# A change to a kernel

A Trainium2 kernel in Tile. Each change is traced through the code before it is run; then its result is given, and at the end why.

## The inputs

From the reference program:

~~~python
D_MODEL = 1024
BATCH = 1
SEQ = 1024
DEPTH = 1
CHUNK = 64
D_MIX = D_MODEL
GLA_W = D_MIX // 2
GLA_HEADS = 4
GLA_DV = GLA_W // GLA_HEADS
GLA_DK = GLA_DV // 2
GLA_QK_W = GLA_HEADS * GLA_DK
GLA_GATE_RANK = 16
GLA_GATE_TAU = 16.0
HGRN_W = D_MIX // 4
HGRN_HEADS = 4
HGRN_DV = HGRN_W // HGRN_HEADS
HGRN_DK = 64
HGRN_QK_W = HGRN_HEADS * HGRN_DK
SB_W = D_MIX - GLA_W - HGRN_W
SB_HEADS = 4
SB_DH = SB_W // SB_HEADS
SB_BLOCK = 128
IN_WIDTHS = (GLA_QK_W, GLA_QK_W, GLA_W, GLA_GATE_RANK, GLA_W,
             HGRN_QK_W, HGRN_QK_W, HGRN_W, HGRN_W,
             SB_W, SB_W, SB_W, SB_W)
D_IN = sum(IN_WIDTHS)
EPS = 1e-6
ROPE_THETA = 500000.0
Q_BLOCK = 128
A_HEADS = 8
A_KV_HEADS = 2
A_HEAD_DIM = 64
A_ROT_DIM = A_HEAD_DIM // 4
IDX_HEADS = 8
IDX_DIM = 64
IDX_ROT_DIM = IDX_DIM // 4
INDEX_TOPK_MAX = 256
B_HEADS = 8
B_Q_RANK = 256
B_KV_RANK = 128
B_NOPE_DIM = 64
B_ROPE_DIM = 32
B_V_DIM = 64
D_FF = 2816
CONV_WIDTH = 3
A_Q_W = A_HEADS * A_HEAD_DIM
def setup_inputs(seed=0):
    out = dict(first_inputs(seed))
    for name, value in second_inputs(seed + 1).items():
        if name != "x":
            out[name + "_2"] = value
    return out
def setup_inputs(seed=0):
    import zlib
    import numpy as np
    out = dict(_drawn_inputs(seed))
    spreads = {}
    factors = {'b_ada': 2.772,
     'b_gla_gate': 5.941,
     'gla_norm_w': 2.953,
     'hgrn_norm_w': 3.839,
     'norm_mix_g_2': 6.475,
     'idx_k_norm_g_2': 8.0,
     'q_a_norm_g_2': 8.0,
     'kv_a_norm_g_2': 8.0,
     'norm_ffn_g_2': 3.757,
     'conv_b_2': 7.852,
     'norm_final_g_2': 2.847}
    for name, (base, spread) in spreads.items():
        noise = np.random.default_rng([zlib.crc32(name.encode()), seed]).standard_normal(out[name].shape)
        drawn = base * np.exp(spread * noise) if base else spread * noise
        out[name] = __import__('jax').numpy.asarray(drawn.astype(out[name].dtype))
    for name, factor in factors.items():
        out[name] = (out[name] * factor).astype(out[name].dtype)
    return out
~~~

## The kernel

This version passes the check below. Parts that the changes do not touch are left out, as marked.

~~~python
import numpy as np
import concourse.bass as bass
import concourse.tile as tile
from concourse import mybir
F32 = mybir.dt.float32
F32R = mybir.dt.float32r
BF16 = mybir.dt.bfloat16
I32 = mybir.dt.int32
U8 = mybir.dt.uint8
AF = mybir.ActivationFunctionType
OP = mybir.AluOpType
PSUM = bass.MemoryType.PSUM
P = 128
T = 1024
D = 1024
NT = T // P
KT = D // P
# ... lines 18 to 25 stand in the diff
    ROFF[_n] = NROW
    NROW += _w
def f_unit(w, cols):
    k = w.shape[0] // P
    a = w[:, cols].reshape(k, P, len(cols)).transpose(1, 0, 2)
    return np.ascontiguousarray(a).reshape(P, 1024)
# ... lines 32 to 39 left out
def ar(a, b):
    return list(range(a, b))
DN_GROUPS = [(0, 4), (4, 8), (8, 12), (12, 16), (16, 20), (20, 22)]
def pack(inp):
    f32 = np.float32
    units, names = [], {}
    def add(name, us):
        names[name] = len(units)
        units.extend(us)
# ... lines 49 to 59 stand in the diff
    add("wo1", t_units(wo, ar(512, 1024)))
    w2 = inp["w_in_2"][0]
    off = np.cumsum([0, 512, 128, 128, 512, 64, 8, 256, 128, 32, 1024, 1024])
    aq, ak, av, iq, ik, iw, cq, ckv, kr, gA, gB = off[:11]
    w2p = np.concatenate([w2, np.zeros((D, 24), f32)], axis=1)
# ... lines 65 to 68 left out
    for nm, b in (("gB", gB), ("gA", gA)):
# ... lines 70 to 77 left out
        for nm in ("b", "a"):
# ... lines 79 to 103 left out
    g2 = np.zeros((P, 256), f32)
    for s in range(4):
        g2[32 * s:32 * s + 16] = inp["w_gla_gate2"][0]
    out["g2"] = g2
# ... lines 108 to 116 stand in the diff
    lv = np.zeros((P, 7, 64), f32)
    for li, m in enumerate(LEVELS):
        s = np.arange(P)[:, None]
        j = np.arange(64)[None, :]
# ... lines 121 to 129 left out
class K:
    def __init__(self, tc, a, out, names, dbg=None, stop=None, fast=True, general=True):
        self.fast, self.general = fast, general
        self.tc, self.nc, self.a, self.out, self.names = tc, tc.nc, a, out, names
        self.dbg = dbg or {}
        self.stop = stop
        self.n = 0
        self.ph = "init"
    def nm(self, s="t"):
        self.n += 1
        return f"{self.ph}_{s}{self.n}"
    def ps(self):
        return self.psp.tile([P, 512], F32, tag="mm", name=self.nm("ps"))
    def pg(self):
        return self.psg.tile([P, 512], F32, tag="g", name=self.nm("pg"))
    def po(self):
        return self.pso.tile([P, 512], F32, tag="o", name=self.nm("po"))
    def ps2(self):
        return self.psb.tile([P, 1024], F32, tag="big", name=self.nm("pb"))
    def t4(self, dt=F32, tag="qkb"):
        return self.tp.tile([P, 1024], dt, tag=tag, name=self.nm(tag), bufs=self.bufs[tag])
    def t8(self, tag="w8"):
# ... lines 152 to 163 stand in the diff
        nc.gpsimd.tensor_tensor(l, raw, h, op=OP.subtract)
        return h, l
    def proj_f(self, wu, evac):
        nc = self.nc
        self.ph = "F"
        wh, wl = wu
        for h in range(2):
            pp = self.ps()
            for k in range(KT):
                ks = slice(k * P, k * P + P)
                nc.tensor.matmul(pp, wh[:, ks], self.hh[h][:, k], start=(k == 0), stop=False)
                nc.tensor.matmul(pp, wh[:, ks], self.hl[h][:, k], start=False, stop=False)
                nc.tensor.matmul(pp, wl[:, ks], self.hh[h][:, k], start=False, stop=(k == KT - 1))
            evac(h, pp)
    def proj_t(self, wus, n, t, po):
        nc = self.nc
        kk = 1024 // n
        hh, hl = self.hh[t // 4], self.hl[t // 4]
        ts = slice((t % 4) * P, (t % 4) * P + P)
        for k in range(KT):
            wh, wl = wus[k // kk]
            cs = slice((k % kk) * n, (k % kk) * n + n)
            nc.tensor.matmul(po, hh[:, k, ts], wh[:, cs], start=(k == 0), stop=False)
            nc.tensor.matmul(po, hh[:, k, ts], wl[:, cs], start=False, stop=False)
            nc.tensor.matmul(po, hl[:, k, ts], wh[:, cs], start=False, stop=(k == KT - 1))
    def hT(self, name):
        return [self.hp.tile([P, KT, 512], F32R, tag="hT", name=self.nm(name), bufs=4) for i in range(2)]
    def expln(self, after=None):
        pl = self.nc.scalar.preload_act_table_set("natural_log_exp_and_others")
        if after is not None:
            self.tc.add_manual_dep(pl.ins, after.ins.name,
                                   mybir.DependencyInfo(mybir.DependencyClass.NoSync, mybir.DependencyReason.DATA),
                                   reason="table after its other use")
    def silu(self, out, in_):
        self.expln(self.nc.scalar.activation(out, in_, AF.Silu))
    def setup(self):
        nc, a = self.nc, self.a
        kp = self.kp
        self.ident = kp.tile([P, P], F32, name="ident")
        nc.sync.dma_start(self.ident, a["k_id"])
        self.idb = kp.tile([P, P], BF16, name="idb")
        nc.vector.tensor_copy(self.idb, self.ident)
        self.ones = kp.tile([P, P], F32, name="ones")
# ... lines 207 to 212 stand in the diff
    def sorted_flag(self):
        nc = self.nc
        self.flag = self.kp.tile([1, 1], I32, name="flag")
        with self.tc.tile_pool(name="fp", bufs=1) as kp:
            pr = kp.tile([1, NT, P], I32, name="fpos")
# ... lines 218 to 220 left out
            mx, mn, ok = [kp.tile([1, NT], F32, name=n) for n in ("fmx", "fmn", "fok")]
# ... lines 222 to 226 left out
    def row_bc(self, name, pool, tag=None):
        w = dict(ROWS)[name]
        t = pool.tile([P, w], F32, name=self.nm("row"))
        r = self.a["rows"]
        self.nc.sync.dma_start(t, bass.AP(tensor=r.tensor, offset=ROFF[name], ap=[[0, P], [1, w]]))
        return t
    def rstd(self, ss, n):
        nc = self.nc
        w = ss.shape[1]
        nc.gpsimd.tensor_scalar(ss, ss, 1.0 / n, EPS, op0=OP.mult, op1=OP.add)
        nc.gpsimd.tensor_tensor(ss, ss, self.nhalf[:, :w], op=OP.pow)
        return ss
    def split(self, src, h, l):
        self.nc.scalar.copy(h, src)
        self.nc.vector.tensor_tensor(l, src, h, op=OP.subtract)
    def block1_h(self):
        nc, a, tc = self.nc, self.a, self.tc
        self.hh, self.hl = self.hT("hh"), self.hT("hl")
        cT = self.kp.tile([P, KT], F32, name="cT")
        nc.sync.dma_start(cT, a["cT"])
# ... lines 247 to 267 stand in the diff
        for k in range(KT):
            ck = cT[:, k:k + 1].to_broadcast([P, 32])
            for j in range(2):
                w = self.t4(tag="tmp")
                nc.sync.dma_start(w, a["wada"][k, j])
                for u in range(2):
# ... lines 274 to 280 stand in the diff
            nc.tensor.transpose(pc[:, j * P:(j + 1) * P], ra[:, j * P:(j + 1) * P], self.ident)
        ada = self.kp.tile([P, 16], F32, name="ada")
        nc.vector.tensor_tensor(ada.rearrange("p (s j) -> p j s", s=4), pc.rearrange("p (j s r) -> p j s r", j=4, s=4)[:, :, :, 0],
                                self.cols[:, C_BADA:C_BADA + 16].rearrange("p (s j) -> p j s", s=4), op=OP.add)
        nc.vector.tensor_scalar(ada[:, 8:16], ada[:, 8:16], 1.0, None, op0=OP.add)
        for k in range(KT):
            hn = self.t4(tag="tmp")
            nc.vector.scalar_tensor_tensor(hn, xT[k], ada[:, 8 + k:9 + k], rb, op0=OP.mult, op1=OP.mult)
            for h in range(2):
                hs = slice(h * 512, (h + 1) * 512)
                nc.scalar.activation(self.hh[h][:, k], hn[:, hs], AF.Identity, bias=ada[:, k:k + 1])
                nc.vector.scalar_tensor_tensor(self.hl[h][:, k], hn[:, hs], ada[:, k:k + 1], self.hh[h][:, k],
                                               op0=OP.add, op1=OP.subtract)
    def ada_gate(self):
        nc = self.nc
# ... lines 296 to 316 stand in the diff
        nc.sync.dma_start(lv[:, :448], a["k_lv"])
        nc.sync.dma_start(lv[:, 448:448 + P], a["k_neg"])
        self.lv = bp.tile([P, 7 * 64], U8, name="lv")
        nc.vector.tensor_copy(self.lv, lv[:, :448])
        self.neg = bp.tile([P, P], BF16, name="neg")
        nc.vector.tensor_copy(self.neg, lv[:, 448:448 + P])
        self.rs = bp.tile([P, T], U8, name="rs")
        nc.vector.memset(self.rs, 1)
        nc.vector.memset(self.rs.rearrange("p (c j) -> p c j", c=NT)[:, :, 0], 0)
        self.QB = [bp.tile([P, 1024], F32, name=f"QB{i}") for i in range(2)]
        for b in self.QB:
            nc.gpsimd.memset(b, 0.0)
# ... lines 329 to 336 stand in the diff
            d = dst[:, h * 512:(h + 1) * 512]
            if scale is None:
                nc.scalar.copy(d, p)
            else:
                nc.scalar.mul(d, p, scale)
        return ev
    def block1_proj(self):
        nc, a, bp = self.nc, self.a, self.bp
# ... lines 345 to 352 left out
        for h in range(2):
            pl = self.ps()
# ... lines 355 to 364 left out
        self.la = [self.t4(), self.t4()]
        for i in range(2):
            z, ls = self.la[i], self.t4(tag="tmp")
            for h in range(2):
                hs = slice(h * 512, (h + 1) * 512)
# ... lines 370 to 378 left out
    def v_proj(self, name, dst):
        us = [self.wget(self.names[name] + j) for j in range(2)]
        for t in range(NT):
            if t % 2 == 0:
                po = self.ps()
# ... lines 384 to 392 stand in the diff
        pd = self.pg()
        for c in range(NT):
# ... lines 395 to 404 stand in the diff
        nc.vector.tensor_tensor(qe, qe, q, op=OP.mult)
        kd = self.t4(tag="tmp")
        nc.vector.tensor_tensor(c8(kd), b3[:, :, P - 1:P].to_broadcast([P, NT, P]), b3, op=OP.subtract)
        nc.scalar.activation(kd, kd, AF.Exp, scale=sc)
        nc.gpsimd.tensor_tensor(kd, kd, k, op=OP.mult)
        eb = self.col(8, "eb")
        nc.scalar.activation(eb, b3[:, :, P - 1], AF.Exp, scale=sc)
        kdT = self.t4(tag="tmp")
# ... lines 413 to 418 left out
        S = self.t4(tag="tmp")[:, :NT * dv].rearrange("p (c d) -> p c d", c=NT)
        for c in range(NT - 1):
            pu = self.po()
            for h in range(2):
                nc.tensor.matmul(pu[64 * h:64 * h + 64, :dv], kdT[:, c * P + 64 * h:c * P + 64 * h + 64],
                                 v[:, c, h * dv:(h + 1) * dv], start=True, stop=True)
            if c == 0:
# ... lines 426 to 522 stand in the diff
        f = self.t4()
        ls = self.t4(tag="tmp")
        lbc = self.lbc[i]
        k = self.t4()
        def ev(h, p):
            hs = slice(h * 512, (h + 1) * 512)
            nc.scalar.activation(ls[:, hs], p, AF.Abs)
            nc.vector.tensor_scalar(f[:, hs], p, 0.0, None, op0=OP.min)
            nc.vector.tensor_scalar(k[:, hs], p, 0.0, None, op0=OP.max)
        self.proj_f(self.wget(N[f"fb{i}"]), ev)
        nc.scalar.activation(ls, ls, AF.Exp, scale=-1.0)
        nc.scalar.activation(ls, ls, AF.Ln, bias=1.0)
# ... lines 535 to 541 left out
        nc.scalar.activation(e, e, AF.Ln, scale=lbc[:, 0:1], bias=lbc[:, 1:2])
# ... lines 543 to 562 left out
    def stick_breaking(self, prep, outs):
        nc = self.nc
        items = []
# ... lines 566 to 568 left out
        state, live, todo = {}, {}, []
# ... lines 570 to 636 left out
    def block1(self):
        nc, tc, N = self.nc, self.tc, self.names
        self.hgrn_lb()
        def fproj(name, scale=None, tag="qkb"):
            d = self.t4(tag=tag)
            self.proj_f(self.wget(N[name]), self.evac_f(d, scale))
            return d
        def vtile(name):
            self.ph = "v"
# ... lines 646 to 653 stand in the diff
                for h in range(2):
                    nc.gpsimd.memset(qs[h][64 * (1 - h):64 * (1 - h) + 64], 0.0)
                def ev(hf, p):
                    for h in range(2):
                        nc.scalar.mul(qs[h][64 * h:64 * h + 64, hf * 512:(hf + 1) * 512], p[64 * h:64 * h + 64], 0.125)
                self.proj_f(self.wget(N[f"qc{i}"]), ev)
            yield query
# ... lines 661 to 697 stand in the diff
        return self.dp.tile(shape, dt, name=self.nm(name))
    def mix_T(self):
# ... lines 700 to 718 stand in the diff
        for k in range(n):
            nc.tensor.transpose(pt[:, k * P:(k + 1) * P], src[:, k * P:(k + 1) * P], self.ident)
# ... lines 721 to 739 stand in the diff
                for k in range(KT):
                    wh, wl = us[k // 2]
                    cs = slice((k % 2) * 512, (k % 2) * 512 + 512)
                    a, b = mh[t // 4][:, k, ts], ml[t // 4][:, k, ts]
                    nc.tensor.matmul(po, a, wh[:, cs], start=(k == 0), stop=False)
# ... lines 745 to 751 stand in the diff
        nc = self.nc
        ss = self.col(1, "rms")
        junk = self.tq.tile([P, 1024], BF16, tag="jk", name=self.nm("junk"), bufs=1)
        nc.scalar.activation(junk[:, :x.shape[1]], x, AF.Square, accum_out=ss)
        return self.rstd(ss, n)
    def to_h(self, x, row, hh, hl, t):
        nc = self.nc
        r = self.rms_col(x)
        hn = self.g4()
        nc.vector.scalar_tensor_tensor(hn, x, r, row, op0=OP.mult, op1=OP.mult)
        ts = slice((t % 4) * P, (t % 4 + 1) * P)
        self.transpose_split(hn, KT, hh[t // 4][:, :, ts], hl[t // 4][:, :, ts])
# ... lines 764 to 771 stand in the diff
            x = self.g4()
            nc.sync.dma_start(x, a["x"][t * P:(t + 1) * P])
            xs.append(x)
        self.x2d = self.dram([NT, P, D], "x2d")
        h2 = [self.slot16(f"h2{i}", F32R, "hT2").rearrange("p (k t) -> p k t", k=KT) for i in range(2)]
        nh, nl = [h2[0], None], [h2[1], None]
        def after(t):
            if t == 4:
                nh[1] = self.hp.tile([P, KT, 512], F32R, tag="hT", name="nh1", bufs=4)
                nl[1] = self.hp.tile([P, KT, 512], F32R, tag="hT", name="nl1", bufs=4)
            self.ph = "x2"
            r = self.rms_col(xs[t])
# ... lines 784 to 790 stand in the diff
        gm = self.row_g4("mix")
        self.hh, self.hl = [[self.slot16("rl", F32R, tag).rearrange("p (k t) -> p k t", k=KT) for tag in ("hT2", "hT")]
# ... lines 793 to 798 left out
    def row_g4(self, name):
        t = self.g4()
        r = self.a["rows"]
        w = dict(ROWS)[name]
        self.nc.sync.dma_start(t[:, :w], bass.AP(tensor=r.tensor, offset=ROFF[name], ap=[[0, P], [1, w]]))
        return t[:, :w]
# ... lines 805 to 807 left out
        nc.vector.tensor_scalar(t, src, 16, None, op0=OP.arith_shift_right)
        nc.vector.tensor_copy(hi, t)
        nc.vector.tensor_scalar(hi, hi, 65536.0, None, op0=OP.mult)
        nc.vector.tensor_scalar(t, src, 0xFFFF, None, op0=OP.bitwise_and)
        nc.vector.tensor_copy(lo, t)
        return hi, lo
    def rope_setup(self):
        nc, a, kp = self.nc, self.a, self.kp2
        self.ph = "rope"
# ... lines 817 to 822 left out
        self.pch, self.pcl = self.halves(pc, lambda dt: kp.tile([P, NT], dt, name=self.nm("ph")))
# ... lines 824 to 834 left out
        self.cc, self.ss = {}, {}
        for r, o in ((8, 0), (16, 8)):
            cc = kp.tile([P, NT, 2, r], F32, name=self.nm("cc"))
            ss = kp.tile([P, NT, 2, r], F32, name=self.nm("ss"))
# ... lines 839 to 848 left out
        eng.tensor_tensor(v(u), x, bc(self.cc[r]), op=OP.mult)
        for j in range(2):
            eng.tensor_tensor(h2(v(w), j), h2(x, 1 - j), h2(bc(self.ss[r]), j), op=OP.mult)
        eng.tensor_tensor(x, v(u), v(w), op=OP.add)
    def causal_bias(self):
        nc, kp = self.nc, self.kp2
        t = self.g4(I32)
        nc.sync.dma_start(t, bass.AP(tensor=self.a["posr"].tensor, offset=0, ap=[[0, P], [1, T]]))
# ... lines 857 to 870 left out
        return self.tq.tile([P, T], BF16, tag="mb", name=self.nm("mb"), bufs=self.bufs["mb"])
# ... lines 872 to 891 left out
        kp = self.kp2
# ... lines 893 to 897 left out
        for nm, sh in (("ckvd", [128]), ("cqd", [256]), ("akvd", [256]), ("aqd", [8, 2, 64]), ("qBd", [8, 96]),
                       ("kBd", [8, 96]), ("vBd", [512])):
            setattr(self, nm, self.dram([NT, P] + sh, nm))
        iks = self.g4(F32R)
        us = self.chunk("c1", 256)
# ... lines 903 to 922 left out
        self.sc = [self.hp.tile([P, 4, T], F32, tag="hT", name=self.nm("isc"), bufs=4) for i in range(2)]
        us = self.chunk("c2", 512)
# ... lines 925 to 964 left out
        us = self.chunk("c3", 512)
# ... lines 966 to 976 left out
        us = self.chunk("c4", 512)
# ... lines 978 to 986 left out
        self.gd = {}
        for nm in ("gB", "gA"):
            for i in range(8):
                d = self.dram([P, 1024], f"{nm}{i}d")
                def ev(h, p):
                    g = self.tq.tile([P, 512], F32, tag="s3", name=self.nm("g3"), bufs=2)
                    nc.scalar.copy(g, p)
                    nc.sync.dma_start(d[:, h * 512:(h + 1) * 512], g)
# ... lines 995 to 997 left out
        nc, kp = self.nc, self.kp2
        self.ph = "topk"
# ... lines 1000 to 1042 left out
        items = [(pair, t, h) for pair in range(4 * len(jobs)) for t in range(NT) for h in range(2)]
        states, live = {}, {}
# ... lines 1045 to 1252 left out
    def branches(self):
        nc = self.nc
        self.ph = "br"
        o = {}
        for nm, src in (("b", self.oB), ("a", self.oA)):
# ... lines 1258 to 1264 left out
        mh, ml = self.hT("gh"), self.hT("gl")
        for i in range(KT):
# ... lines 1267 to 1273 left out
            for h in range(2):
                hs = slice(h * 512, (h + 1) * 512)
# ... lines 1276 to 1288 left out
        self.mhl = (mh, ml)
    def block2_out(self):
        nc = self.nc
        mh, ml = self.mhl
        gf = self.row_g4("ffn")
        xs = []
# ... lines 1295 to 1300 left out
        def after(t):
            if t == 4:
                nh[1] = self.hp.tile([P, KT, 512], F32R, tag="hT", name=self.nm("fh1"), bufs=4)
# ... lines 1304 to 1310 stand in the diff
        nc = self.nc
        self.ph = "ffn"
        ws = [self.slot16(f"ws{i}") for i in range(2)]
# ... lines 1314 to 1343 left out
        def down(j):
            for c in range(2):
                wh, wl = self.wget(self.names[f"dn{j}_{c}"])
                self.ph = "dn"
                for t in range(NT):
                    po = self.ps()
                    ts = slice(t * P, (t + 1) * P)
                    for k in range(2):
                        hi, lo = act[2 * j + k]
                        cs = slice(k * 512, (k + 1) * 512)
# ... lines 1354 to 1365 left out
        self.ph = "fin"
# ... lines 1367 to 1371 left out
    def block2(self, causal):
        self.causal = causal
        pool = self.tc.tile_pool
        with pool(name=self.nm("kp2"), bufs=1, reuse_waits="tile") as self.kp2:
            self.bufs = {"g4": 7 if causal else 6, "mb": 2, "r": 2}
            with pool(name=self.nm("tq2"), bufs=1, reuse_waits="tile") as self.tq:
# ... lines 1378 to 1387 left out
            with pool(name=self.nm("tq3"), bufs=1, reuse_waits="tile") as self.tq:
# ... lines 1389 to 1394 left out
        self.bufs = {"g4": 4}
        with pool(name=self.nm("tq4"), bufs=1, reuse_waits="tile") as self.tq:
            self.branches()
        self.bufs = {"g4": 8}
        with pool(name=self.nm("tq5"), bufs=1, reuse_waits="tile") as self.tq:
            self.block2_out()
            self.ffn()
    def build(self):
        tc = self.tc
        pool = tc.tile_pool
        with pool(name="kp", bufs=1) as self.kp, pool(name="cp", bufs=3) as self.cp, \
                pool(name="psp", bufs=2, space=PSUM) as self.psp, pool(name="psb", bufs=2, space=PSUM) as self.psb, \
                pool(name="psg", bufs=1, space=PSUM) as self.psg, pool(name="pso", bufs=1, space=PSUM) as self.pso, \
# ... lines 1408 to 1419 stand in the diff
                self.bufs = {"g4": 15}
                with pool(name="tq1", bufs=1, reuse_waits="tile") as self.tq:
# ... lines 1422 to 1427 left out
            with tc.If(self.nc.values_load(self.flag, min_val=0, max_val=1) == 0):
                with pool(name="h2q", bufs=2, reuse_waits="tile") as self.h2p:
                    self.bufs = {"g4": 8}
                    with pool(name="tq0", bufs=1, reuse_waits="tile") as self.tq:
# ... lines 1432 to 1445 left out
~~~

## The check

Each version is built for the chip and then run in the instruction-level simulator with its race detector on. The run must end, and the outputs must be finite and agree with the reference within bounds. A version can fail by a data race, a semaphore race, a deadlock, NaN or inf, wrong values, a read of memory that it has not written, or a refusal by the build. The simulator fills memory that was never written with NaN and refuses most reads of bytes that still belong to an earlier tile. Tile gives a tile its slot at its first write; tiles of one tag take their slots in the order in which the code first writes them, while other ready work may be reordered; a deadlock over slots is found when the kernel is built.

## Change 1, to the kernel above

~~~diff
--- before.py
+++ after.py
@@ -18,8 +18,8 @@
 EPS = 1e-6
 BIG = float(np.float32(np.array(1e30, mybir.dt.np(BF16))))
 LEVELS = (64, 32, 16, 8, 4, 2, 1)
-C_BADA, C_GLAB, C_LB, C_CW, C_CB, NCOL = 0, 24, 26, 28, 28 + 132, 28 + 132 + 44
-ROWS = (("gla_norm", 128), ("hgrn_norm", 64), ("final1", 1024), ("mix", 1024), ("idxk", 64),
+C_BADA, C_GLAB, C_LB, C_CW, C_CB, C_NW, NCOL = 0, 24, 26, 28, 28 + 132, 28 + 132 + 44, 28 + 132 + 44 + 2
+ROWS = (("final1", 1024), ("mix", 1024), ("idxk", 64),
         ("qa", 256), ("kva", 128), ("ffn", 1024), ("final2", 1024), ("bgate", 1024))
 ROFF, NROW = {}, 0
 for _n, _w in ROWS:
@@ -49,11 +49,12 @@
     w1 = inp["w_in"][0]
     o = np.cumsum([0, 256, 256, 512, 16, 512, 256, 256, 256, 256, 256, 256, 256, 256])
     qa, ka, va, lra, ga, qb, fb, ib, gb, qc, kc, vc, gc = o[:13]
-    for nm, b in (("qa", qa), ("ka", ka), ("qb", qb), ("fb", fb), ("qc", qc), ("kc", kc), ("gc", gc)):
+    for nm, b in (("qa", qa), ("ka", ka), ("qb", qb), ("fb", fb), ("qc", qc), ("kc", kc), ("gc", gc), ("gb", gb)):
         for i in range(2):
             add(f"{nm}{i}", [f_unit(w1, ar(b + i * 128, b + i * 128 + 128))])
-    for nm, b in (("va0", va), ("va1", va + 256), ("ib", ib), ("vc", vc), ("ga0", ga), ("ga1", ga + 256),
-                  ("gb", gb)):
+    for i in range(4):
+        add(f"ga{i}", [f_unit(w1, ar(ga + i * 128, ga + i * 128 + 128))])
+    for nm, b in (("va0", va), ("va1", va + 256), ("ib", ib), ("vc", vc)):
         add(nm, t_units(w1, ar(b, b + 256)))
     wo = inp["w_out"][0]
     add("wo0", t_units(wo, ar(0, 512)))
@@ -108,9 +109,10 @@
     out["cols"] = np.ascontiguousarray(np.concatenate([
         inp["b_ada"][0].reshape(24, P).T, inp["b_gla_gate"][0].reshape(2, P).T,
         inp["hgrn_lb_logits"][0].reshape(2, P).T,
-        inp["conv_w_2"][0].reshape(3 * 44, P).T, inp["conv_b_2"][0].reshape(44, P).T], axis=1))
+        inp["conv_w_2"][0].reshape(3 * 44, P).T, inp["conv_b_2"][0].reshape(44, P).T,
+        inp["gla_norm_w"][0][:, None], np.tile(inp["hgrn_norm_w"][0], 2)[:, None]], axis=1))
     out["rows"] = np.concatenate([
-        inp["gla_norm_w"][0], inp["hgrn_norm_w"][0], inp["final_norm_w"], inp["norm_mix_g_2"][0],
+        inp["final_norm_w"], inp["norm_mix_g_2"][0],
         inp["idx_k_norm_g_2"][0], inp["q_a_norm_g_2"][0], inp["kv_a_norm_g_2"][0],
         inp["norm_ffn_g_2"][0], inp["norm_final_g_2"], inp["b_ada"][0][2048:]])[None, :]
     out["k_id"] = np.eye(P, dtype=f32)
@@ -152,12 +154,10 @@
         return self.tp.tile([P, 2048], F32, tag=tag, name=self.nm(tag), bufs=self.bufs[tag])
     def col(self, w=1, tag="col"):
         return self.cp.tile([P, w], F32, tag=f"{tag}{w}", name=self.nm("c"), bufs=3)
-    def wget(self, idx, scale_bc=None):
+    def wget(self, idx):
         nc = self.nc
         raw = self.wp.tile([P, 1024], F32, tag="raw", name=self.nm("raw"), bufs=2)
         nc.sync.dma_start(raw, self.a["wu"][idx])
-        if scale_bc is not None:
-            nc.gpsimd.tensor_tensor(raw, raw, scale_bc, op=OP.mult)
         h = self.wp.tile([P, 1024], F32R, tag="wh", name=self.nm("wh"), bufs=4)
         l = self.wp.tile([P, 1024], F32R, tag="wl", name=self.nm("wl"), bufs=4)
         nc.gpsimd.tensor_scalar(h, raw, 1.0, 0.0, op0=OP.mult, op1=OP.add)
@@ -207,6 +207,12 @@
         nc.vector.memset(self.ones, 1.0)
         self.cols = kp.tile([P, NCOL], F32, name="cols")
         nc.sync.dma_start(self.cols, a["cols"])
+        self.ones2 = kp.tile([P, P], F32, name="ones2")
+        nc.vector.memset(self.ones2, 0.0)
+        for h in range(2):
+            nc.vector.memset(self.ones2[64 * h:64 * h + 64, 64 * h:64 * h + 64], 1.0)
+        self.epsc = kp.tile([P, 1], F32, name="epsc")
+        nc.vector.memset(self.epsc, EPS)
         self.nhalf = kp.tile([P, 8], F32, name="nhalf")
         nc.vector.memset(self.nhalf, -0.5)
         self.sorted_flag()
@@ -247,21 +253,18 @@
         nc.scalar.activation(cT, cT, AF.Silu)
         self.cT = cT
         xT = []
-        for k2 in range(KT // 2):
-            x8 = self.t8().rearrange("p (k t) -> p k t", k=2)
-            nc.sync.dma_start(x8, a["xT"][:, 2 * k2:2 * k2 + 2])
-            xT += [x8[:, 0], x8[:, 1]]
+        for k in range(KT):
+            xT.append(self.t4() if k < 6 else self.t8("w8")[:, :1024])
+            nc.sync.dma_start(xT[k], a["xT"][:, k])
         pr = [self.pg(), self.po()]
         for k in range(KT):
             sq = self.t4(tag="tmp")
             nc.scalar.activation(sq, xT[k], AF.Square)
             for h in range(2):
                 nc.tensor.matmul(pr[h], self.ones, sq[:, h * 512:(h + 1) * 512], start=(k == 0), stop=(k == KT - 1))
-        rb = self.t4()
-        epsc = self.col(1, "eps")
-        nc.vector.memset(epsc, EPS)
+        rb = self.gt("mx")
         for h in range(2):
-            sq = nc.scalar.activation(rb[:, h * 512:(h + 1) * 512], pr[h], AF.Sqrt, scale=1.0 / D, bias=epsc)
+            sq = nc.scalar.activation(rb[:, h * 512:(h + 1) * 512], pr[h], AF.Sqrt, scale=1.0 / D, bias=self.epsc)
         self.expln(sq)
         nc.vector.reciprocal(rb, rb)
         pa = self.ps()
@@ -274,7 +277,7 @@
                     s = 2 * j + u
                     nc.tensor.matmul(pa[32 * s:32 * s + 32], ck, w[:, u * 512:(u + 1) * 512],
                                      start=(k == 0), stop=(k == KT - 1))
-        ra = self.t4()
+        ra = self.gt("mx")
         nc.vector.tensor_copy(ra[:, :512], pa)
         pc = self.ps()
         for j in range(4):
@@ -296,21 +299,18 @@
         self.ph = "ada"
         pa = self.pg()
         for k in range(KT):
-            w = self.g4()
+            w = self.gt("gf")
             nc.sync.dma_start(w, self.a["wada"][k, 2])
             for s in range(4):
                 nc.tensor.matmul(pa[32 * s:32 * s + 32, :256], self.cT[:, k:k + 1].to_broadcast([P, 32]),
                                  w[:, s * 256:(s + 1) * 256], start=(k == 0), stop=(k == KT - 1))
-        r = self.g4()
+        r = self.gt("gf")
         nc.vector.tensor_copy(r[:, :256], pa[:, :256])
-        r0 = self.a["rows"]
-        nc.sync.dma_start(self.gate, bass.AP(tensor=r0.tensor, offset=ROFF["bgate"], ap=[[0, P], [1, D]]))
+        self.agd = self.dram([1, D], "agd")
         for s in range(4):
-            pb = self.pg()
-            nc.tensor.matmul(pb[:, :256], self.ident[:, 32 * s:32 * s + 1].to_broadcast([P, P]), r[:, :256],
-                             start=True, stop=True)
-            g = self.gate[:, s * 256:(s + 1) * 256]
-            nc.vector.tensor_tensor(g, g, pb[:, :256], op=OP.add)
+            nc.sync.dma_start(self.agd[:, s * 256:(s + 1) * 256], r[32 * s:32 * s + 1, :256])
+    def gt(self, tag):
+        return self.gp.tile([P, 1024], F32, tag=tag, name=self.nm(tag), bufs=self.bufs[tag])
     def load_b1_consts(self):
         nc, a, bp = self.nc, self.a, self.bp
         lv = self.t4(tag="tmp")
@@ -329,8 +329,6 @@
         self.nqb = 0
         self.h2 = bp.tile([P, 2], F32, name="h2")
         nc.sync.dma_start(self.h2, a["k_h2"])
-        self.glaw = self.row_bc("gla_norm", bp)
-        self.hgw = self.row_bc("hgrn_norm", bp)
     def evac_f(self, dst, scale=None):
         nc = self.nc
         def ev(h, p):
@@ -384,9 +382,10 @@
             self.proj_t(us, 256, t, po[:, (t % 2) * 256:(t % 2) * 256 + 256])
             if t % 2 == 1:
                 self.nc.scalar.copy(dst[:, t - 1:t + 1, :], po.rearrange("p (c n) -> p c n", c=2))
-    def gla_levels(self, q, k, b, sc, v, dv):
-        nc = self.nc
-        self.ph = f"gla{sc:.2f}"
+    def gla_start(self, g):
+        nc = self.nc
+        q, k, b, sc, v, dv = (g[n] for n in ("q", "k", "b", "sc", "v", "dv"))
+        self.ph = f"gla{dv}"
         c8 = lambda t: t.rearrange("p (c j) -> p c j", j=P)
         pr = self.t4(tag="tmp")
         nc.gpsimd.tensor_tensor(pr, q, k, op=OP.mult)
@@ -395,10 +394,6 @@
             nc.tensor.matmul(pd[:, c * 2:c * 2 + 2], pr[:, c * P:(c + 1) * P], self.h2, start=True, stop=True)
         dg = self.col(16, "dg")
         nc.vector.tensor_copy(dg, pd[:, :16])
-        ST = self.t8()
-        st3 = ST.rearrange("p (c t) -> p c t", t=P)
-        in0 = bass.AP(tensor=self.ident.tensor, offset=self.ident.offset, ap=[list(self.ident.ap[0]), [0, 16], [1, P]])
-        nc.gpsimd.tensor_tensor(st3, in0, dg.rearrange("p (c o) -> p c o", o=1).to_broadcast([P, 16, P]), op=OP.mult)
         b3 = c8(b)
         qe = self.t4(tag="tmp")
         nc.scalar.activation(qe, b, AF.Exp, scale=sc)
@@ -426,97 +421,113 @@
                 nc.vector.tensor_copy(S[:, 1], pu[:, :dv])
             else:
                 nc.vector.scalar_tensor_tensor(S[:, c + 1], S[:, c], eb[:, c:c + 1], pu[:, :dv], op0=OP.mult, op1=OP.add)
-        for li, m in enumerate(LEVELS):
-            X = self.t4(tag="tmp")
-            x4 = X.rearrange("p (n w m) -> p n w m", w=2, m=m)
-            b4 = b.rearrange("p (n w m) -> p n w m", w=2, m=m)
-            q5 = q.rearrange("p (c n w m) -> p c n w m", c=NT, w=2, m=m)
-            x5 = X.rearrange("p (c n w m) -> p c n w m", c=NT, w=2, m=m)
-            k4 = k.rearrange("p (n w m) -> p n w m", w=2, m=m)
-            nb = T // (2 * m)
-            ref = b4[:, :, 0, m - 1:m].to_broadcast([P, nb, m])
-            nc.vector.tensor_tensor(x4[:, :, 1], b4[:, :, 1], ref, op=OP.subtract)
-            if m > 1:
-                nc.vector.tensor_tensor(x4[:, :, 0], ref, b4[:, :, 0], op=OP.subtract)
-                nc.scalar.activation(X, X, AF.Exp, scale=sc)
-                nc.gpsimd.tensor_tensor(x4[:, :, 0], x4[:, :, 0], k4[:, :, 0], op=OP.mult)
-            else:
-                nc.scalar.activation(x4[:, :, 1], x4[:, :, 1], AF.Exp, scale=sc)
-                nc.gpsimd.tensor_scalar(x4[:, :, 0], k4[:, :, 0], 1.0, 0.0, op0=OP.mult, op1=OP.add)
-            QB = self.QB[self.nqb % 2]
-            self.nqb += 1
-            qb5 = QB.rearrange("p (c h n m) -> p c h n m", c=NT, h=2, m=m)
-            for h in range(2):
-                hs = slice(64 * h, 64 * h + 64)
-                eng = nc.vector if h else nc.gpsimd
-                eng.tensor_tensor(qb5[hs, :, h], x5[hs, :, :, 1], q5[hs, :, :, 1], op=OP.mult)
-            pl = self.ps2()
-            for c in range(NT):
-                cs = slice(c * P, (c + 1) * P)
-                nc.tensor.matmul(pl[:, cs], X[:, cs], QB[:, cs], start=True, stop=True)
-            dst = ST.rearrange("p (x n w m) -> p x n w m", x=16, w=2, m=m)[:, :, :, 1]
-            lv = bass.AP(tensor=self.lv.tensor, offset=self.lv.offset + li * 64,
-                         ap=[list(self.lv.ap[0]), [0, 16], [m, 64 // m], [1, m]])
-            nc.vector.copy_predicated(dst, lv, pl.rearrange("p (x n m) -> p x n m", x=16, m=m))
-        return st3, qe, S
-    def gla_out(self, lev, v, dv, mix, moff):
-        nc = self.nc
-        st3, qe, S = lev
+        g.update(dg=dg, qe=qe, S=S)
+    def gla_diag(self, g):
+        self.ph = f"gla{g['dv']}"
+        ST = self.t8("ST")
+        st3 = ST.rearrange("p (c t) -> p c t", t=P)
+        in0 = bass.AP(tensor=self.ident.tensor, offset=self.ident.offset, ap=[list(self.ident.ap[0]), [0, 16], [1, P]])
+        self.nc.gpsimd.tensor_tensor(st3, in0, g["dg"].rearrange("p (c o) -> p c o", o=1).to_broadcast([P, 16, P]), op=OP.mult)
+        g.update(ST=ST, st3=st3)
+    def gla_level_a(self, g, li):
+        nc = self.nc
+        b, sc, m = g["b"], g["sc"], LEVELS[li]
+        self.ph = f"gla{g['dv']}"
+        X = self.t4(tag="tmp")
+        g["X", li] = X
+        x4 = X.rearrange("p (n w m) -> p n w m", w=2, m=m)
+        b4 = b.rearrange("p (n w m) -> p n w m", w=2, m=m)
+        nb = T // (2 * m)
+        ref = b4[:, :, 0, m - 1:m].to_broadcast([P, nb, m])
+        nc.vector.tensor_tensor(x4[:, :, 1], b4[:, :, 1], ref, op=OP.subtract)
+        if m > 1:
+            nc.vector.tensor_tensor(x4[:, :, 0], ref, b4[:, :, 0], op=OP.subtract)
+            nc.scalar.activation(X, X, AF.Exp, scale=sc)
+        else:
+            nc.scalar.activation(x4[:, :, 1], x4[:, :, 1], AF.Exp, scale=sc)
+    def gla_level_b(self, g, li):
+        nc = self.nc
+        q, k, m, X = g["q"], g["k"], LEVELS[li], g["X", li]
+        self.ph = f"gla{g['dv']}"
+        x4 = X.rearrange("p (n w m) -> p n w m", w=2, m=m)
+        k4 = k.rearrange("p (n w m) -> p n w m", w=2, m=m)
+        q5 = q.rearrange("p (c n w m) -> p c n w m", c=NT, w=2, m=m)
+        x5 = X.rearrange("p (c n w m) -> p c n w m", c=NT, w=2, m=m)
+        QB = self.QB[self.nqb % 2]
+        self.nqb += 1
+        g["QB", li] = QB
+        qb5 = QB.rearrange("p (c h n m) -> p c h n m", c=NT, h=2, m=m)
+        for h in range(2):
+            hs = slice(64 * h, 64 * h + 64)
+            eng = nc.vector if h else nc.gpsimd
+            eng.tensor_tensor(qb5[hs, :, h], x5[hs, :, :, 1], q5[hs, :, :, 1], op=OP.mult)
+        if m > 1:
+            nc.gpsimd.tensor_tensor(x4[:, :, 0], x4[:, :, 0], k4[:, :, 0], op=OP.mult)
+        else:
+            nc.gpsimd.tensor_scalar(x4[:, :, 0], k4[:, :, 0], 1.0, 0.0, op0=OP.mult, op1=OP.add)
+    def gla_level_c(self, g, li):
+        self.ph = f"gla{g['dv']}"
+        pl = self.ps2()
+        X, QB = g.pop(("X", li)), g.pop(("QB", li))
+        for c in range(NT):
+            cs = slice(c * P, (c + 1) * P)
+            self.nc.tensor.matmul(pl[:, cs], X[:, cs], QB[:, cs], start=True, stop=True)
+        g["pl", li] = pl
+    def gla_level_d(self, g, li):
+        m = LEVELS[li]
+        self.ph = f"gla{g['dv']}"
+        dst = g["ST"].rearrange("p (x n w m) -> p x n w m", x=16, w=2, m=m)[:, :, :, 1]
+        lv = bass.AP(tensor=self.lv.tensor, offset=self.lv.offset + li * 64,
+                     ap=[list(self.lv.ap[0]), [0, 16], [m, 64 // m], [1, m]])
+        self.nc.vector.copy_predicated(dst, lv, g.pop(("pl", li)).rearrange("p (x n m) -> p x n m", x=16, m=m))
+    def gla_out(self, g):
+        nc = self.nc
+        st3, qe, S, v, dv = (g[n] for n in ("st3", "qe", "S", "v", "dv"))
         self.ph = f"go{dv}"
-        per = 512 // dv
-        for h in range(2):
-            ss = self.col(8, "ss")
-            ot = self.t4(tag="tmp")
-            for c0 in range(0, NT, per):
-                po = self.pg()
-                for c in range(c0, c0 + per):
-                    d = po[:, (c - c0) * dv:(c - c0 + 1) * dv]
-                    nc.tensor.matmul(d, st3[:, 2 * c + h], v[:, c, h * dv:(h + 1) * dv],
-                                     start=True, stop=(c == 0))
-                    if c:
-                        nc.tensor.matmul(d, qe[64 * h:64 * h + 64, c * P:(c + 1) * P],
-                                         S[64 * h:64 * h + 64, c], start=False, stop=True)
-                sq = self.t4(tag="tmp")[:, :512]
+        outs = []
+        for i in range(2 * dv // P):
+            o = self.gt("mx")
+            for c0 in range(0, NT, 4):
+                po = self.po()
+                for c in range(c0, c0 + 4):
+                    cs = slice((c - c0) * P, (c - c0 + 1) * P)
+                    for h in ((i,) if dv == P else range(2)):
+                        d = po[:, cs] if dv == P else po[64 * h:64 * h + 64, cs]
+                        nc.tensor.matmul(d, v[:, c, h * dv:(h + 1) * dv], st3[:, 2 * c + h], start=True, stop=(c == 0))
+                        if c:
+                            nc.tensor.matmul(d, S[64 * h:64 * h + 64, c], qe[64 * h:64 * h + 64, c * P:(c + 1) * P],
+                                             start=False, stop=True)
+                sq = self.t4(tag="tmp")
+                r = sq[:, 512:]
+                sq = sq[:, :512]
                 nc.scalar.activation(sq, po, AF.Square)
-                nc.scalar.copy(ot[:, c0 * dv:c0 * dv + 512], po)
-                nc.vector.tensor_reduce(ss[:, c0:c0 + per], sq.rearrange("p (c d) -> p c d", d=dv),
-                                        axis=mybir.AxisListType.X, op=OP.add)
-            self.rstd(ss, dv)
-            o3 = ot.rearrange("p (c d) -> p c d", c=NT) if dv == P else ot[:, :512].rearrange("p (c d) -> p c d", c=NT)
-            nc.gpsimd.tensor_tensor(o3, o3, ss.rearrange("p (c o) -> p c o", o=1).to_broadcast([P, NT, dv]), op=OP.mult)
-            mo = mix[:, :, moff + h * dv:moff + (h + 1) * dv]
-            nc.gpsimd.tensor_tensor(mo, mo, o3, op=OP.mult)
-    def gates(self, name):
-        nc = self.nc
-        self.ph = "gates"
-        g = self.t8()
-        g3 = g.rearrange("p (c n) -> p c n", c=NT)
-        us = [self.wget(self.names[name] + j) for j in range(2)]
-        for t in range(NT):
-            if t % 2 == 0:
-                po = self.ps()
-            self.proj_t(us, 256, t, po[:, (t % 2) * 256:(t % 2) * 256 + 256])
-            if t % 2 == 1:
-                nc.scalar.copy(g3[:, t - 1:t + 1], po.rearrange("p (c n) -> p c n", c=2))
-        d = self.dp.tile([P, 2048], F32, name=self.nm("gd"))
-        nc.sync.dma_start(d, g)
+                pn = self.pg()
+                nc.tensor.matmul(pn, self.ones if dv == P else self.ones2, sq, start=True, stop=True)
+                nc.scalar.activation(r, pn, AF.Ln, scale=1.0 / dv, bias=self.epsc)
+                nc.scalar.activation(r, r, AF.Exp, scale=-0.5)
+                nc.vector.tensor_tensor(o[:, c0 * P:c0 * P + 512], po, r, op=OP.mult)
+            outs.append(o)
+        return outs
+    def gated(self, name, o, w=None, spilled=False):
+        nc = self.nc
+        self.ph = "gate"
+        g = self.gt("gf")
+        def ev(h, p):
+            self.silu(g[:, h * 512:(h + 1) * 512], p)
+        if spilled:
+            t = self.gt("mx")
+            nc.sync.dma_start(t, o)
+            o = t
+        self.proj_f(self.wget(self.names[name]), ev)
+        if w is None:
+            nc.vector.tensor_tensor(o, o, g, op=OP.mult)
+        else:
+            nc.vector.scalar_tensor_tensor(o, o, self.cols[:, C_NW + w:C_NW + w + 1], g, op0=OP.mult, op1=OP.mult)
+        return o
+    def spill(self, t):
+        d = self.dram([P, 1024], "sp")
+        self.nc.sync.dma_start(d, t)
         return d
-    def gate_load(self, d, normw, dv):
-        nc = self.nc
-        self.ph = "gl"
-        g = self.t8()
-        nc.sync.dma_start(g, d)
-        self.silu(g, g)
-        if normw is not None:
-            m3 = g.rearrange("p (h d) -> p h d", d=dv)
-            w3 = bass.AP(tensor=normw.tensor, offset=normw.offset,
-                         ap=[list(normw.ap[0]), [0, 2048 // dv], [1, dv]])
-            nc.gpsimd.tensor_tensor(m3, m3, w3, op=OP.mult)
-        return g.rearrange("p (c n) -> p c n", c=NT)
-    def mix_store(self, j, g):
-        if not hasattr(self, "mixd"):
-            self.mixd = self.dp.tile([NT, P, 768], F32, name="mixd")
-        self.nc.sync.dma_start(self.mixd[:, :, j * 256:(j + 1) * 256].rearrange("c p n -> p c n"), g)
     def hgrn_prep(self, i):
         nc = self.nc
         N = self.names
@@ -646,8 +657,7 @@
             d = self.t8().rearrange("p (c n) -> p c n", c=NT)
             self.v_proj(name, d)
             return d
-        gd = {}
-        self.mixF = [self.t4(tag="mixF") for i in range(2)]
+        outs = [self.gt("mx") for i in range(2)]
         def prep(i, state):
             qs = [self.t4(), self.t4()]
             def query():
@@ -661,37 +671,58 @@
             def key():
                 state[i] = qs, fproj(f"kc{i}"), state[0][2] if i else vtile("vc"), i * 128
             yield key
-        self.stick_breaking(prep, self.mixF)
-        for nm in ("ga0", "ga1"):
-            gd[nm] = self.gates(nm)
+        self.stick_breaking(prep, outs)
         self.block1_proj()
-        for i in range(2):
-            q = fproj(f"qa{i}", 0.125)
-            k = fproj(f"ka{i}")
-            v = vtile(f"va{i}")
-            lev = self.gla_levels(q, k, self.la[i], 1.0 / 16.0, v, 128)
-            g = self.gate_load(gd[f"ga{i}"], self.glaw, 128)
-            self.gla_out(lev, v, 128, g, 0)
-            self.mix_store(i, g)
-        vb = vtile("ib")
-        for i in range(2):
-            vi = vb[:, :, i * 128:(i + 1) * 128]
-            q, k, f = self.hgrn_prep(i)
-            lev = self.gla_levels(q, k, f, 1.0, vi, 64)
-            if i == 0:
-                gd["gb"] = self.gates("gb")
-                g = self.gate_load(gd["gb"], self.hgw, 64)
+        def tile(i):
+            g = {"dv": P if i < 2 else 64, "sc": 1.0 / 16.0 if i < 2 else 1.0}
+            if i < 2:
+                def qk():
+                    g.update(q=fproj(f"qa{i}", 0.125), k=fproj(f"ka{i}"), b=self.la[i])
+                steps = [qk, lambda: g.update(v=vtile(f"va{i}"))]
             else:
-                for j in range(2):
-                    gc = fproj(f"gc{j}")
-                    self.silu(gc, gc)
-                    nc.vector.tensor_tensor(self.mixF[j], self.mixF[j], gc, op=OP.mult)
-            self.gla_out(lev, vi, 64, g, i * 128)
-        self.mix_store(2, g)
-        if "mix" in self.dbg:
-            nc.sync.dma_start(self.dbg["mix"].rearrange("(c p) n -> c p n", p=P), self.mixd)
-            for i in range(2):
-                nc.sync.dma_start(self.dbg["mixF"][i], self.mixF[i])
+                def qk():
+                    g["q"], g["k"], g["b"] = self.hgrn_prep(i - 2)
+                def val():
+                    if i == 2:
+                        self.vb = vtile("ib")
+                    g["v"] = self.vb[:, :, (i - 2) * P:(i - 1) * P]
+                steps = [qk, val]
+            return g, steps
+        gs, steps = tile(0)
+        for f in steps:
+            f()
+        self.gla_start(gs)
+        self.gla_diag(gs)
+        items = [(i, li) for i in range(4) for li in range(len(LEVELS))]
+        tiles = {0: gs}
+        heads = {}
+        stages = (self.gla_level_a, self.gla_level_b, self.gla_level_c, self.gla_level_d)
+        for n in range(len(items) + 3):
+            if n < len(items):
+                i, li = items[n]
+                if li == 0 and i < 3:
+                    tiles[i + 1], steps = tile(i + 1)
+                    for f in steps:
+                        f()
+                if li == 4 and i < 3:
+                    self.gla_start(tiles[i + 1])
+            for d, f in enumerate(stages):
+                if 0 <= n - d < len(items):
+                    i, li = items[n - d]
+                    f(tiles[i], li)
+                    if d == 3 and li == len(LEVELS) - 1:
+                        heads[i] = self.gla_out(tiles[i])
+                        if i < 2:
+                            heads[i] = [self.spill(o) for o in heads[i]]
+                        if i < 3:
+                            self.gla_diag(tiles[i + 1])
+                        if i == 0:
+                            self.mix = {6 + j: self.spill(self.gated(f"gc{j}", outs[j])) for j in range(2)}
+                            self.ada_gate()
+        for j in range(4):
+            self.mix[j] = self.spill(self.gated(f"ga{j}", heads[j // 2][j % 2], 0, True))
+        for j in range(2):
+            self.mix[4 + j] = self.gated(f"gb{j}", heads[2 + j][0], 1)
     def g4(self, dt=F32, tag="g4"):
         return self.tq.tile([P, 1024], dt, tag=tag, name=self.nm(tag), bufs=self.bufs[tag])
     def dram(self, shape, name, dt=F32):
@@ -700,19 +731,18 @@
         nc = self.nc
         self.ph = "mixT"
         mh, ml = self.hT("mh"), self.hT("ml")
-        for j in range(2):
-            for h in range(2):
-                src = self.mixF[j][:, h * 512:(h + 1) * 512]
-                nc.scalar.copy(mh[h][:, 6 + j], src)
-                nc.vector.tensor_tensor(ml[h][:, 6 + j], src, mh[h][:, 6 + j], op=OP.subtract)
+        src = {}
+        for j in (6, 7, 0, 1, 2, 3, 4, 5):
+            src[j] = self.mix[j]
+            if j not in (4, 5):
+                src[j] = self.g4()
+                nc.sync.dma_start(src[j], self.mix[j])
+        for h in range(2):
+            for j in (6, 7, 0, 1, 2, 3, 4, 5):
+                x = src[j][:, h * 512:(h + 1) * 512]
+                nc.scalar.copy(mh[h][:, j], x)
+                nc.vector.tensor_tensor(ml[h][:, j], x, mh[h][:, j], op=OP.subtract)
         return mh, ml
-    def mix_T_t(self, t, mh, ml):
-        nc = self.nc
-        self.ph = "mixT"
-        m = self.g4()
-        nc.sync.dma_start(m[:, :768], self.mixd[t])
-        self.transpose_split(m, 6, mh[t // 4][:, 0:6, (t % 4) * P:(t % 4 + 1) * P],
-                             ml[t // 4][:, 0:6, (t % 4) * P:(t % 4 + 1) * P])
     def transpose_split(self, src, n, h, l):
         nc = self.nc
         pt = self.ps2()
@@ -721,19 +751,11 @@
         p3 = pt[:, :n * P].rearrange("p (k t) -> p k t", k=n)
         nc.scalar.copy(h, p3)
         nc.vector.tensor_tensor(l, p3, h, op=OP.subtract)
-    def out_proj(self, mh, ml, names, xs, gate=None, before=None, after=None):
+    def out_proj(self, mh, ml, names, xs, after, gate=None):
         nc = self.nc
         for c in range(2):
-            us = []
-            for j in range(4):
-                sc = None
-                if gate is not None:
-                    sc = bass.AP(tensor=gate.tensor, offset=gate.offset + c * 512,
-                                 ap=[list(gate.ap[0]), [0, 2], [1, 512]])
-                us.append(self.wget(self.names[names[c]] + j, sc))
+            us = [self.wget(self.names[names[c]] + j) for j in range(4)]
             for t in range(NT):
-                if c == 0 and before is not None:
-                    before(t)
                 self.ph = "op"
                 po = self.ps()
                 ts = slice((t % 4) * P, (t % 4 + 1) * P)
@@ -745,7 +767,12 @@
                     nc.tensor.matmul(po, a, wl[:, cs], start=False, stop=False)
                     nc.tensor.matmul(po, b, wh[:, cs], start=False, stop=(k == KT - 1))
                 xc = xs[t][:, c * 512:(c + 1) * 512]
-                nc.vector.tensor_tensor(xc, xc, po, op=OP.add)
+                if gate is None:
+                    nc.vector.tensor_tensor(xc, xc, po, op=OP.add)
+                else:
+                    y = self.tq.tile([P, 512], F32, tag="y", name=self.nm("y"), bufs=2)
+                    nc.vector.tensor_tensor(y, po, gate[:, c * 512:(c + 1) * 512], op=OP.mult)
+                    nc.gpsimd.tensor_tensor(xc, xc, y, op=OP.add)
                 if c == 1:
                     after(t)
     def rms_col(self, x, n=D):
@@ -764,8 +791,9 @@
     def block1_out(self):
         nc, a = self.nc, self.a
         mh, ml = self.mhl
-        self.gate = self.g4()
-        self.ada_gate()
+        gate, gb = self.g4(), self.row_g4("bgate")
+        nc.sync.dma_start(gate, bass.AP(tensor=self.agd.tensor, offset=self.agd.offset, ap=[[0, P], [1, D]]))
+        nc.vector.tensor_tensor(gate, gate, gb, op=OP.add)
         fw, gm = self.row_g4("final1"), self.row_g4("mix")
         xs = []
         for t in range(NT):
@@ -784,7 +812,7 @@
             nc.vector.scalar_tensor_tensor(xs[t], xs[t], r, fw, op0=OP.mult, op1=OP.mult)
             nc.sync.dma_start(self.x2d[t], xs[t])
             self.to_h(xs[t], gm, nh, nl, t)
-        self.out_proj(mh, ml, ("wo0", "wo1"), xs, self.gate, lambda t: self.mix_T_t(t, mh, ml), after)
+        self.out_proj(mh, ml, ("wo0", "wo1"), xs, after, gate)
         self.hh, self.hl = nh, nl
     def block2_load(self):
         nc = self.nc
@@ -1304,7 +1332,7 @@
                 nl[1] = self.hp.tile([P, KT, 512], F32R, tag="hT", name=self.nm("fl1"), bufs=4)
             self.ph = "h3"
             self.to_h(xs[t], gf, nh, nl, t)
-        self.out_proj(mh, ml, ("wp0", "wp1"), xs, after=after)
+        self.out_proj(mh, ml, ("wp0", "wp1"), xs, after)
         self.hh, self.hl = nh, nl
         self.xs = xs
     def ffn(self):
@@ -1408,12 +1436,14 @@
                 pool(name="wp", bufs=3) as self.wp, pool(name="dp", bufs=1, space=bass.MemoryType.DRAM) as self.dp, \
                 pool(name="hp", bufs=1) as self.hp:
             self.setup()
-            self.bufs = {"qkb": 6, "tmp": 5, "w8": 4, "mixF": 2}
-            with pool(name="bp", bufs=1) as self.bp, pool(name="tp", bufs=8) as self.tp:
-                self.block1_h()
-                self.load_b1_consts()
-                self.block1()
-                self.mhl = self.mix_T()
+            self.bufs = {"qkb": 6, "tmp": 5, "w8": 2, "ST": 1, "mx": 3, "gf": 2, "g4": 6}
+            with pool(name="gp", bufs=1) as self.gp:
+                with pool(name="bp", bufs=1) as self.bp, pool(name="tp", bufs=8) as self.tp:
+                    self.block1_h()
+                    self.load_b1_consts()
+                    self.block1()
+                with pool(name="tg", bufs=1, reuse_waits="tile") as self.tq:
+                    self.mhl = self.mix_T()
             if self.stop == "b1":
                 return
             with pool(name="h2p", bufs=2, reuse_waits="tile") as self.h2p:
~~~

### Trace

1. The diff, hunk by hunk.
- Constants and packing: `C_NW` adds two columns to `cols`; `gla_norm` and `hgrn_norm` leave `rows`; `ga` and `gb` become `f_unit` weights.
- `wget` loses `scale_bc`. `setup` adds `ones2` [128,128] and `epsc` [128,1].
- `block1_h`: xT uses six `qkb` tiles and two `w8` tiles; `rb` and `ra` use tag `mx`.
- `ada_gate`: tag `gf`, result to DRAM `agd`.
- `gla_levels` splits into start, diag and stages a, b, c, d (tags `tmp`, `ST`, PSUM `big`).
- `gla_out`: transposed output in `mx`, `po` and `pg`, scratch in `tmp`.
- `gates`, `gate_load` and `mix_store` become `gated` and `spill`. `block1` becomes a pipeline over 28 levels. `mix_T` reads spilled tiles.
- `out_proj` gains tag `y`. `block1_out` loads `agd` plus `bgate`.
- `build`: `tmp` 5, `w8` 2, `ST` 1, `mx` 3, `gf` 2, `g4` 6, in nested pools.

2. Column constants. Old NCOL is 204. Now `C_NW` = 204 and NCOL = 206. The pack yields 24+2+2+132+44+1+1 = 206. `gated` reads column 204 or 205. The hgrn weight is tiled twice, 64+64 = 128 rows, matching two heads per tile. `ROFF` is built from `ROWS`, whose order still matches the concatenation. This agrees.

3. Norm operands. `ones2` is cleared, then its two diagonal 64×64 blocks are set before use. Its matmul therefore sums each 64-row head. `epsc` is set in `setup`. For dv = 64, outputs go to partitions 0..63 and 64..127, which are different quadrants, so one head's `start=True` does not clear the other's bits by the Trainium skill's PSUM page. Within a head, each chunk's pair of matmuls closes before the next chunk starts; finished chunks only lose bits, not data. `nc.vector.tensor_tensor(..., po, r, ...)` has one PSUM input. No fault here.

4. `ada_gate`. Each s writes 32 rows of `pa`; row 32*s of `r` is copied to columns s*256 onward of `agd`. Four times 256 fills 1024 before `block1_out` reads them. `cT` is in `kp`. Legal, and written in full.

5. Tag `mx`, three slots. `rb` and `ra` are dead by the time `outs` is filled. In `gla_out(0)`, `outs[0]`, `outs[1]` and the first `o` fill three slots. Does the second `o` hang? The first `o`'s `spill` depends only on that tile, so it can run as ready work and free its slot. Later, two hgrn heads stay live and the third slot serves the `ga` reloads in turn. Closed.

6. Tag `w8`, two slots. va0 and va1 fill them; `ib` is requested at n = 7 while `gla_out(0)`, at n = 9, still needs va0. Only the `ib` projection, through `ps`, has to stand back; `gla_out` uses `po` and `pg`. `ib` alone forms no cycle.

7. The pipeline by hand. Items n = 0..6 are tile 0, n = 7..13 tile 1. Per n the code does: heads, `gla_start` if li == 4, then a(n), b(n-1), c(n-2), d(n-3). At n = 4 `gla_start(tiles[1])` writes pr, qe1, kd, kdT, S1, all in `tmp`. Users of qe0 and S0 are the matmuls in `gla_out(tiles[0])`, which runs after d(9-3), that is n = 9. So from n = 4 to n = 9 four tmp tiles are pinned: qe0, S0, qe1, S1. With `"tmp": 5`, one slot is left.

8. Does `gla_start` at n = 4 itself stall? X2 and X3 are live then, with qe0 and S0; pr takes the fifth slot, and qe1 follows it. kd needs X2's release, by c(2). Whether kdT's transposes take a `big` buffer ahead of that c(2) stands in left-out lines 413 to 418. With other PSUM buffers c(2) is ready work and this point clears. The verdict does not rest on it.

9. Trips n = 5..8, granting step 8. X4, X5, X6 use the one free slot in turn, each released by its own c stage. At n = 7 a(tile 1, li 0) writes X(1,0), at n = 8 X(1,1), at n = 9 X(1,2). PSUM `big` has two slots: pl(0,5), pl(0,6), then pl(1,0) after d(0,5), then pl(1,1) after d(0,6). ST0 exists, so both d stages run. Matmuls c(1,0) and c(1,1) run, release X(1,0) and X(1,1), and X(1,2) takes the single tmp slot. The b stages need only q, k, X and QB, so nothing earlier is blocked by them.

10. At n = 9, after d(0,6), comes `gla_out(tiles[0])`. Its `sq = self.t4(tag="tmp")` is first written after X(1,2) by tag order. Slots now: qe0, S0, qe1, S1, X(1,2). Which of them can be released?
- qe1 and S1: only by `gla_out(tiles[1])`, later.
- qe0 and S0: by all matmuls of `gla_out(0)`, including c0 = 4 and the second output. Those write a new `po`, and `pso` has `bufs=1`. The first `po` is held until Square and the final multiply have read it; Square writes `sq`. Not free.
- X(1,2): by c(1,2), which writes pl(1,2).

11. Can c(1,2) be moved ahead as ready work? `ps2` has two slots, holding pl(1,0) and pl(1,1). pl(1,0) is released by `copy_predicated` in d(1,0), whose destination is `g["ST"]` of tile 1, after `gla_diag(tiles[1])` writes it. `ST` has one slot, still ST0. ST0 is released by the last `st3` matmul of `gla_out(0)`, which is behind `sq`. The ring is: `sq` needs X(1,2)'s slot, c(1,2) needs pl(1,0)'s slot, d(1,0) needs ST1, ST1 needs ST0 free, ST0 needs `gla_out(0)`, and that needs `sq`. Reordering cannot break it, since every edge is a data or slot edge in tag order.

12. Could X(1,2) fail to come before `sq`, leaving the slot to `sq`? Stage d = 0 in `enumerate(stages)` runs before d = 3 in the same trip, and `gla_out` is called inside d = 3. X(1,2)'s first write is the subtract in `gla_level_a`, so it precedes. The order stands.

13. Remaining places. In `mix_T` six `g4` tiles match `"g4": 6`; the live `mix[4]` and `mix[5]` are in `gp`, which outlives `tp`. In `out_proj`, `y` on GpSimd is SBUF only, and the PSUM read is on Vector. Both are sound.

14. Weighing. Indices, rows, norms and the gate are consistent. The slot ring in steps 10 and 11 is met on every schedule, or an earlier stall at step 8 precedes it with the same kind of failure. The forecast is a deadlock over slots, found at build.

Verdict before the run: it deadlocks (chance of passing: 6 in 100).

### Result

The version deadlocked.

~~~text
DeadlockException: Deadlock detected!
Tile gla128_ST381_2963 (needed by I-2964, InstTensorTensor from kernel.py::430) is waiting for a slot of tag 'ST' of pool 'tp' (bufs=1); all of that tag's slots are held by gla128_ST280_2002.
Tile gla128_wh436_3285 (needed by I-3287, InstTensorScalarPtr from kernel.py::163) is waiting for a slot of tag 'wh' of pool 'wp' (bufs=4); all of that tag's slots are held by gate_wh384_2968, gate_wh391_3032, v_wh350_2634, v_wh353_2640.
Tile gate_raw528_3911 (needed by I-3912, InstDMACopy from kernel.py::160) is waiting for a slot of tag 'raw' of pool 'wp' (bufs=2); all of that tag's slots are held by F_raw442_3358, gla128_raw435_3283.
Tile v_w8348_2631 (needed by I-2693, InstTensorCopy from kernel.py::384) is waiting for a slot of tag 'w8' of pool 'tp' (bufs=2); all of that tag's slots are held by v_w8252_1725, v_w8293_2122.
Tile v_ps357_2744 (needed by I-2745, InstMatmult from kernel.py::186) is waiting for a slot of tag 'mm' of pool 'psp' (bufs=2); all of that tag's slots are held by v_ps355_2644, v_ps356_2694.
Tile go128_po369_2911 (needed by I-2912, InstMatmult from kernel.py::496) is waiting for a slot of tag 'o' of pool 'pso' (bufs=1); all of that tag's slots are held by go128_po366_2896.
Tile go128_tmp367_2904 (needed by I-2905, InstActivation from kernel.py::503) is waiting for a slot of tag 'tmp' of pool 'tp' (bufs=5); all of that tag's slots are held by gla128_tmp266_1951, gla128_tmp272_1973, gla128_tmp313_2392, gla128_tmp319_2414, gla128_tmp363_2878.
Tile gla128_pb427_3237 (needed by I-3238, InstMatmult from kernel.py::474) is waiting for a slot of tag 'big' of pool 'psb' (bufs=2); all of that tag's slots are held by gla128_pb364_2885, gla128_pb408_3156.
If the tiles on a line above must be live at the same time, raise bufs= for their tag or give some of them another tag.
  line 1472, in kernel: with tile.TileContext(nc, schedule_with_timeline_sim=True) as tc:
~~~

## Trying a fix

Steps 10 to 12 found it. `go128_tmp367_2904` is `sq`; `gla128_tmp363_2878` matches X(1,2); `gla128_ST381_2963` is ST1, blocked by `gla128_ST280_2002`, ST0. Moving `sq` to `gf`, idle until `gla_out(0)` ends, cuts the ring without adding a slot.

~~~diff
--- before.py
+++ after.py
@@ -498,5 +498,5 @@
                             nc.tensor.matmul(d, S[64 * h:64 * h + 64, c], qe[64 * h:64 * h + 64, c * P:(c + 1) * P],
                                              start=False, stop=True)
-                sq = self.t4(tag="tmp")
+                sq = self.gt("gf")
                 r = sq[:, 512:]
                 sq = sq[:, :512]
~~~

`gla_out` then asks nothing of `tmp`, so ST0, qe0, S0 and va0 can be released and the `w8`, `mm` and `wh` waits should clear behind them. `gf` is shared with `ada_gate` and `gated`, whose tiles are released without a later `gla_out`. The two `gf` slots already exist, so no space is added. The risk left is a second fault, such as in the gate or `out_proj`, that the deadlock hid. Chance of passing: 77 in 100.

The patched version passed the check.

The pass confirms that the ring ran through the `tmp` wait of `sq` and that no second fault shows in the simulator; the patched version was not run on a chip. The patch cures the fault and keeps the overlap of tiles. `gf` no longer serves `gated` and `ada_gate` alone: their first tiles now queue behind `sq`.

## Why change 1 failed

Tiles of one tag take their slots in the order in which the code first writes them, and a slot is free only after its tile's last use. The rule comes from the stated Tile rules and the message. Before the change, each tile's `gla_levels` and `gla_out` ran one after the other in the code, so no later tile's `qe` and `S` came ahead of `sq`, and ST used tag `w8` with four slots.

On a chip. The build stops while the instructions are being ordered, so no program exists and nothing reaches a chip.

The trace in hindsight. Steps 7, 10, 11 and 12 decided it.

Step 6 is false in "Only the `ib` projection, through `ps`, has to stand back". The `gated` projections of gc0 and gc1 take `mm` tiles after it in written order and wait too. They are not part of the ring.

Step 8 left open a doubt that rested on left-out lines. The build got past that point, since X(1,2) already held its slot. Step 14's alternative of an earlier stall did not occur.

To carry over. When a serial loop over tiles becomes a software pipeline, list at the handover trip every tile of each tag that is still live, then follow each waiting tile's release through the other tags, single-slot ones such as `ST` first, until the chain ends or closes on itself.
